# A change to a kernel

A Trainium2 kernel in raw Bass for eight cores. Each change is traced through the code before it is run; then its result is given, and at the end why.

## The inputs

From the reference program:

~~~python
D_MODEL = 1024
BATCH = 4
SEQ = 4096
DEPTH = 1
N_Q_HEADS = 16
N_KV_HEADS = 4
HEAD_DIM = 64
Q_WIDTH = N_Q_HEADS * HEAD_DIM
KV_WIDTH = N_KV_HEADS * HEAD_DIM
WINDOW = 128
BLOCK = 128
GMLP_WIDTH = 1024
GMLP_GROUPS = 8
GMLP_GROUP_DIM = GMLP_WIDTH // GMLP_GROUPS
CHUNK = 128
D_FF = 4 * D_MODEL
LN_EPS = 1e-5
DEEPNORM_ALPHA = (2 * DEPTH) ** 0.25
DEEPNORM_BETA = (8 * DEPTH) ** -0.25
IN_SPLITS = (Q_WIDTH, KV_WIDTH, KV_WIDTH, 2 * GMLP_WIDTH, D_MODEL, D_MODEL)
IN_WIDTH = sum(IN_SPLITS)
kernel_name = "hybrid_swa_gmlp_gated_deepnorm"
def setup_inputs(seed: int = 0) -> dict:
    key = jax.random.key(seed)
    ks = jax.random.split(key, 18)
    f32 = jnp.float32
    L = DEPTH
    def nrm(k, shape, s):
        return jax.random.normal(k, shape, f32) * s
    return {
        "x": jax.random.normal(ks[0], (BATCH, SEQ, D_MODEL), f32),
        "w_in": nrm(ks[1], (L, D_MODEL, IN_WIDTH), D_MODEL ** -0.5),
        "b_in": nrm(ks[2], (L, IN_WIDTH), 0.02),
        "attn_sinks": nrm(ks[3], (L, N_Q_HEADS), 0.5),
        "gmlp_ln_g": 1.0 + nrm(ks[4], (L, GMLP_WIDTH), 0.05),
        "gmlp_ln_b": nrm(ks[5], (L, GMLP_WIDTH), 0.02),
        "gmlp_w_s": nrm(ks[6], (L, GMLP_GROUPS, CHUNK, CHUNK), CHUNK ** -0.5),
        "gmlp_b_s": 1.0 + nrm(ks[7], (L, GMLP_GROUPS, CHUNK), 0.1),
        "w_branch_attn": nrm(ks[8], (L, Q_WIDTH, D_MODEL), Q_WIDTH ** -0.5),
        "w_branch_gmlp": nrm(ks[9], (L, GMLP_WIDTH, D_MODEL), GMLP_WIDTH ** -0.5),
        "w_out": nrm(ks[10], (L, D_MODEL, D_MODEL), DEEPNORM_BETA * D_MODEL ** -0.5),
        "ln1_g": 1.0 + nrm(ks[11], (L, D_MODEL), 0.05),
        "ln1_b": nrm(ks[12], (L, D_MODEL), 0.02),
        "w_up": nrm(ks[13], (L, D_MODEL, D_FF), D_MODEL ** -0.5),
        "w_down": nrm(ks[14], (L, D_FF, D_MODEL), DEEPNORM_BETA * D_FF ** -0.5),
        "ln2_g": 1.0 + nrm(ks[15], (L, D_MODEL), 0.05),
        "ln2_b": nrm(ks[16], (L, D_MODEL), 0.02),
    }
~~~

## The kernel

This version passes the check below. Parts that the changes do not touch are left out, as marked.

~~~python
import contextlib
import numpy as np
import concourse.bass as bass
import concourse.mybir as mybir
from concourse.bass_utils import run_bass_kernel_spmd
F32 = mybir.dt.float32
BF16 = mybir.dt.bfloat16
AF = mybir.ActivationFunctionType
ALU = mybir.AluOpType
AX = mybir.AxisListType
D = 1024
SEQ = 4096
BATCH = 4
NCORES = 8
TOK = 2048
NB = 8
G = NB * 128
NG = TOK // G
NSLOT = 6
ALPHA = 2.0 ** 0.25
EPS = 1e-5
IN_W = 5632
DFF = 4096
NEG = -1.0e30
class Buf:
    __slots__ = ("name", "last_w", "readers")
    def __init__(self, name):
        self.name = name
        self.last_w = None
        self.readers = []
class Op:
    __slots__ = ("eng", "fn", "deps", "dma", "chan", "ndma", "signal", "ev_sem", "ev_val", "cost", "table", "alt")
    def __init__(self, eng, fn, dma, chan, ndma):
        self.eng = eng
        self.fn = fn
        self.deps = set()
        self.dma = dma
        self.chan = chan
# ... lines 39 to 45 left out
ENGS = ("pe", "act", "dve", "pool", "sp")
class Prog:
    def __init__(self, nc, same_engine_sync=True):
        self.nc = nc
        self.ops = {e: [] for e in ENGS}
        self.same_engine_sync = same_engine_sync
    def op(self, eng, fn, reads=(), writes=(), dma=False, chan=None, ndma=1):
        o = Op(eng, fn, dma, chan, ndma)
        for b in reads:
            if b.last_w is not None:
                o.deps.add(b.last_w)
        for b in writes:
            if b.last_w is not None:
                o.deps.add(b.last_w)
            for r in b.readers:
                o.deps.add(r)
        for b in reads:
            b.readers.append(o)
        for b in writes:
            b.last_w = o
            b.readers = []
        o.deps.discard(o)
        if dma:
            if chan is None:
                chan = (list(writes) + list(reads))[0]
            o.chan = chan
        self.ops[eng].append(o)
        return o
    @staticmethod
    def alias_after(new_bufs, old_bufs):
        acc = []
        for b in old_bufs:
            if b.last_w is not None:
                acc.append(b.last_w)
            acc += b.readers
        for nb in new_bufs:
            nb.readers = nb.readers + acc
# ... lines 83 to 137 left out
    def build(self, final_waits=()):
# ... lines 139 to 165 left out
        with contextlib.ExitStack() as st:
            esem = {e: st.enter_context(nc.semaphore("s_" + e)) for e in ENGS if e != "sp"}
            csem = {id(c): st.enter_context(nc.semaphore("c_%d" % i)) for i, c in enumerate(chans)}
# ... lines 169 to 206 left out
            def _(eng):
                run("pe", eng)
            @block.scalar
            def _(eng):
                run("act", eng)
            @block.vector
            def _(eng):
                run("dve", eng)
            @block.gpsimd
            def _(eng):
                run("pool", eng)
            @block.sync
            def _(eng):
                run("sp", eng, tail=final_waits)
def build_program():
    nc = bass.Bass("TRN2", target_bir_lowering=False)
    def din(name, shape):
        return nc.dram_tensor(name, list(shape), F32, kind="ExternalInput").ap()
    NW = 33
# ... lines 226 to 238 left out
    amask0_d = din("amask0", [128, 256])
    ident_d = din("ident", [128, 128])
    y_d = nc.dram_tensor("y", [TOK, D], F32, kind="ExternalOutput").ap()
    with contextlib.ExitStack() as st:
        def sb(name, shape, dt=F32):
            return st.enter_context(nc.sbuf_tensor(name, list(shape), dt))
        P = Prog(nc)
        xT = sb("xT_s", [128, 8 * (G + 128)], BF16)
        xp = {"h": xT[:, 0:1024].rearrange("p (k t) -> p k t", k=8),
              0: xT[:, 1024:5120].rearrange("p (k t) -> p k t", k=8), 1: xT[:, 5120:9216].rearrange("p (k t) -> p k t", k=8)}
        reg1 = sb("reg1", [128, 8192], F32)
        reg2 = sb("reg2", [128, 2, 8, 512], BF16)
        reg3 = sb("reg3", [128, 2, 8, 512], BF16)
        reg4 = sb("reg4", [128, 2, 8, 512], BF16)
        VW = 66
        KD = 4 * (G + 128)
        regK = sb("regK", [128, KD + (NB + 1) * 4 * VW], BF16)
        ring = [sb("ring%d" % i, [128, 4096], BF16) for i in range(NSLOT)]
        scr = sb("scr", [128, 12, 512], F32)
        lnbuf = sb("lnbuf", [128, 2, 1024], F32)
        Cg = sb("Cg", [128, 8, 128], F32)
        wsTb = sb("wsTb", [128, 8, 128], BF16)
        masks = sb("masks", [128, 2, 256], F32)
        ablk = sb("ablk", [128, 2, 4, 256], BF16)
        bcol = sb("bcol_s", [128, 52])
        hgate = sb("hgate", [128, 16])
        brow = sb("brow_s", [128, 256])
        identb = sb("identb", [128, 128], BF16)
        sinks = sb("sinks_s", [128, 16])
        negsink = sb("negsink", [128, 16])
        negsk4 = sb("negsk4", [128, 4])
        mhalf = sb("mhalf", [128, 1])
        NST = 4
        lst = sb("lst", [128, NST, 16])
        fin = sb("fin", [128, 24])
        B_fin = Buf("fin")
        amx = sb("amx", [128, 3, 8])
        bes = sb("bes", [128, 3, 32])
        den = sb("den", [128, 2, 8])
        ps = st.enter_context(nc.psum_tensor("ps", [128, 8, 512], F32))
        r1b = reg1[:].bitcast(BF16)
        uT = r1b[:, 8192:16384].rearrange("p (e t) -> p e t", e=8)
        vln = r1b[:, 0:8192].rearrange("p (b f) -> p b f", b=NB)
        mixb = reg1[:].rearrange("p (h e t) -> p h e t", h=2, e=8)
        x1 = reg1[:].rearrange("p (b f) -> p b f", b=NB)
        sgT = reg2
        x1T = reg2
        attnT = reg3
        qT = reg4
        mixT = reg4
        hreg = [reg3, reg4]
        kdT = regK[:, 0:KD].rearrange("p (h t) -> p h t", h=4)
        Vaug = regK[:, KD:].rearrange("p (b h w) -> p b h w", b=NB + 1, h=4)
        rK32 = regK[:, 0:6144].bitcast(F32)
        xres = [rK32[:, i * 1024:(i + 1) * 1024] for i in range(3)]
        bzv = rK32[:, 0:1024]
        B_ps = [Buf("ps%d" % i) for i in range(8)]
        B_h = [Buf("h%d" % i) for i in range(12)]
        B_ring = [[Buf("ring%d" % i)] for i in range(NSLOT)]
        B_st = [Buf("st%d" % i) for i in range(NST)]
        B_amx = [Buf("amx%d" % i) for i in range(3)]
        B_bes = [Buf("bes%d" % i) for i in range(3)]
        B_den = [Buf("den%d" % i) for i in range(2)]
        B_ablk = [Buf("ablk%d" % i) for i in range(2)]
        B_ln = Buf("ln")
        C = {n: Buf(n) for n in ("bcol", "hgate", "brow", "ident", "sinks", "wsT", "tril", "Cg", "wsTb", "masks", "mhalf", "ones", "warm")}
        def h2(i):
            return scr[:, i:i + 2, :].rearrange("p a n -> p (a n)"), [B_h[i], B_h[i + 1]]
        def h1(i):
            return scr[:, i, :], [B_h[i]]
        cyc = {}
        def rot(name, n):
            v = cyc.get(name, 0)
            cyc[name] = (v + 1) % n
            return v
        pool = {"banks": list(range(8)), "i": 0}
        def set_banks(banks):
            pool["banks"] = banks
            pool["i"] = 0
        spb = {"i": 0}
        def sbank():
            spb["i"] ^= 1
            return 6 + spb["i"]
        def bank():
            b = pool["banks"][pool["i"] % len(pool["banks"])]
            pool["i"] += 1
            return b
        def bank2():
            while pool["banks"][pool["i"] % len(pool["banks"])] % 2:
                pool["i"] += 1
            b = bank()
            bank()
            return b
        def flat2(b):
            return ps[:, b:b + 2, :].rearrange("p b n -> p (b n)")
        def timed(o, cost, table=None):
            o.cost = cost
            o.table = table
            return o
        def width(ap):
            n = 1
            for d_ in ap.shape[1:]:
                n *= d_
            return n
        def dve_cost(ap):
            return 0.17 + width(ap) / 940.0
        def tt(out, in0, in1, op, R, W, eng="dve"):
            return timed(P.op(eng, lambda e: e.tensor_tensor(out=out, in0=in0, in1=in1, op=op), reads=R, writes=W), dve_cost(out))
        def stt(out, in0, scalar, in1, op0, op1, R, W):
            return timed(P.op("dve", lambda e: e.scalar_tensor_tensor(out=out, in0=in0, scalar=scalar, in1=in1, op0=op0, op1=op1),
                              reads=R, writes=W), dve_cost(out))
        def ts(out, in0, s1, op0, R, W, s2=None, op1=None):
            if op1 is None:
                return timed(P.op("dve", lambda e: e.tensor_scalar(out=out, in0=in0, scalar1=s1, scalar2=None, op0=op0), reads=R, writes=W), dve_cost(out))
            return timed(P.op("dve", lambda e: e.tensor_scalar(out=out, in0=in0, scalar1=s1, scalar2=s2, op0=op0, op1=op1), reads=R, writes=W),
                         0.17 + width(out) / 1500.0)
        def act(out, in_, func, R, W, bias=0.0, scale=1.0):
            tab = "gelu" if func == AF.Gelu_apprx_tanh else "exp" if func == AF.Exp else None
            return timed(P.op("act", lambda e: e.activation(out=out, in_=in_, func=func, bias=bias, scale=scale), reads=R, writes=W),
                         0.28 + width(out) / 1120.0, tab)
        def either(out, in_, R, W, bias=None):
            func, b_ = (AF.Copy, 0.0) if bias is None else (AF.Identity, bias)
            o = timed(P.op("act", lambda e: e.activation(out=out, in_=in_, func=func, bias=b_, scale=1.0), reads=R, writes=W),
                      0.28 + width(out) / 1120.0)
            if bias is None:
                o.alt = (lambda e: e.tensor_copy(out=out, in_=in_), 0.17 + width(out) / 1500.0)
            else:
                o.alt = (lambda e: e.tensor_scalar(out=out, in0=in_, scalar1=bias, scalar2=None, op0=ALU.add), dve_cost(out))
            return o
        def cp(out, in_, R, W):
            return timed(P.op("dve", lambda e: e.tensor_copy(out=out, in_=in_), reads=R, writes=W), 0.17 + width(out) / 1500.0)
        def ld(dst, src, W, after=()):
            o = timed(P.op("sp", lambda e: e.dma_start(out=dst, in_=src), writes=W, dma=True), width(dst) / 600.0)
            o.deps.update(after)
            return o
        def mm8(out, lhs, rhs, R, W):
            pairs = [(lhs(k), rhs(k)) for k in range(8)]
            def f(e):
                r = None
                for k, (a, b) in enumerate(pairs):
                    r = e.matmul(out, lhsT=a, rhs=b, start=(k == 0), stop=(k == 7))
                return r
            return timed(P.op("pe", f, reads=R, writes=W), 8 * 0.216 * width(out) / 512)
        stream = []
        for g in range(NG):
            stream += [(g, "zv", 0), (g, "zv", 1), (g, "zu", 0), (g, "zu", 1), (g, "kv", 0), (g, "q", 0), (g, "q", 1)]
            stream += [(g, "gb", i) for i in range(4)]
            stream += [(g, "ga", i) for i in range(4)]
            stream += [(g, "o", 0), (g, "o", 1)]
# ... lines 388 to 391 left out
        def ring_pump():
            while rs["free"] and rs["next"] < len(stream):
                cid, i = stream[rs["next"]], rs["next"] % NW
                rs["next"] += 1
                s = rs["free"].pop(0)
                rs["where"][cid] = s
                new = Buf("ringn")
                Prog.alias_after([new], B_ring[s])
                B_ring[s] = [new]
                timed(P.op("pool", (lambda i, s: lambda e: e.dma_start(out=ring[s][:, :], in_=wst_d[i]))(i, s), writes=[new], dma=True,
                           chan=ring_chan[s]), 6.7)
        ring_chan = [Buf("ringc%d" % i) for i in range(NSLOT)]
        def acquire(cid):
            ring_pump()
            s = rs["where"][cid]
            return ring[s], B_ring[s]
        def w8(cid):
            s, b = acquire(cid)
            return s[:, :].rearrange("p (k n) -> p k n", k=8), b
        def w8p(cid, hf):
            s, b = acquire(cid)
            return s[:, hf * 2048:(hf + 1) * 2048].rearrange("p (k n) -> p k n", k=8), b
        def release(cid):
            s = rs["where"].pop(cid)
            rs["free"].append(s)
            ring_pump()
        B_x = {"h": [Buf("xh")], 0: [Buf("x0_%d" % i) for i in range(4)], 1: [Buf("x1")]}
        def load_x(g, part):
            src = xh_d[g] if part == "h" else xt_d[2 * g + part]
            timed(P.op("pool", lambda e: e.dma_start(out=xp[part].rearrange("p k t -> p (k t)"), in_=src),
                       writes=B_x[part], dma=True, chan=B_x[part][0]), 1.7 if part == "h" else 6.7)
        B_bzv = Buf("bzv")
        B_cst = Buf("cst")
# ... lines 425 to 443 left out
        B_ring[0] = [Buf("r0_%d" % i) for i in range(8)]
        def first(dst, src, i, n, B):
            timed(P.op("pool", lambda e: e.dma_start(out=dst[:, i * n:(i + 1) * n], in_=src[:, i * n:(i + 1) * n]),
                       writes=[B[i]], dma=True), 1.75 * n / 1024)
# ... lines 448 to 458 left out
        def fb(e):
            e.matmul(ps[:, 6, :], lhsT=ones1, rhs=rowz[:, 0:512], start=True, stop=True)
            return e.matmul(ps[:, 7, :], lhsT=ones1, rhs=rowz[:, 512:1024], start=True, stop=True)
# ... lines 462 to 468 left out
        ones = r3f[:, 1280:1344].bitcast(BF16)
        B_tri, B_idf = Buf("tri"), Buf("idf")
        def load_consts(after):
            ld(t2, trilT_d[:, :], [B_tri], after)
            ld(t01, wsT_d.rearrange("p g t -> p (g t)"), [B_cst], after)
            ld(idf, ident_d[:, :], [B_idf], after)
            ld(Cg[:].rearrange("p g t -> p (g t)"), bs_d[:, :], [C["Cg"]], after)
        def load_more_consts(after):
            ld(brow[:], brow_d[:, :], [C["brow"]], after)
            ld(masks[:, 0, :], amask_d[:, :], [C["masks"]], after)
            ld(sinks[:], sinks_d[:, :], [C["sinks"]], after)
            ld(masks[:, 1, :], amask0_d[:, :], [C["masks"]], after)
        def prepare_consts():
            tt(wsTb[:], t01.rearrange("p (g t) -> p g t", g=8), t2.unsqueeze(1).broadcast_to([128, 8, 128]), ALU.mult,
               [B_cst, B_tri], [C["wsTb"]])
            cp(identb[:], idf, [B_idf], [C["ident"]])
            P.op("dve", lambda e: e.memset(ones, 1.0), writes=[C["ones"]])
        def spatial_bias():
            b = bank2()
            def fC(e):
                e.matmul(ps[:, b, :], lhsT=ones, rhs=wsTb[:, 0:4, :].rearrange("p g t -> p (g t)"), start=True, stop=True)
                return e.matmul(ps[:, b + 1, :], lhsT=ones, rhs=wsTb[:, 4:8, :].rearrange("p g t -> p (g t)"), start=True, stop=True)
            timed(P.op("pe", fC, reads=[C["ones"], C["wsTb"]], writes=[B_ps[b], B_ps[b + 1]]), 0.45)
            for gi in range(8):
                stt(Cg[:, gi, :], ps[:, b + gi // 4, (gi % 4) * 128:(gi % 4 + 1) * 128], bcol[:, 40 + gi:41 + gi], Cg[:, gi, :],
                    ALU.mult, ALU.add, [B_ps[b + gi // 4], C["bcol"], C["Cg"]], [C["Cg"]])
        def prepare_sinks():
            ts(negsink[:], sinks[:], -1.0, ALU.mult, [C["sinks"]], [C["sinks"]])
            P.op("dve", lambda e: e.tensor_reduce(out=negsk4[:], in_=negsink[:].rearrange("p (h j) -> p h j", h=4), axis=AX.X, op=ALU.min),
                 reads=[C["sinks"]], writes=[C["sinks"]])
        def load_ln(idx, after=()):
            ld(lnbuf[:], lnrep_d[:, 2 * idx:2 * idx + 2, :], [B_ln], after)
        def ln_stats(src, R, eps, halves=(0, 1), s=None):
            if s is None:
                s = rot("st", NST)
            t, b = lst[:, s, :], B_st[s]
            for h in halves:
                timed(P.op("dve", (lambda h: lambda e: e.bn_stats(out=t[:, h * 6:h * 6 + 6], in_=src[:, h * 512:(h + 1) * 512]))(h), reads=R, writes=[b]), 0.79)
            if 1 in halves:
                timed(P.op("dve", lambda e: e.bn_aggr(out=t[:, 12:14], in_=t[:, 0:12]), reads=[b], writes=[b]), 0.31)
                ts(t[:, 14:15], t[:, 13:14], eps, ALU.add, [b], [b])
                timed(P.op("pool", lambda e: e.tensor_tensor(out=t[:, 15:16], in0=t[:, 14:15], in1=mhalf[:, 0:1], op=ALU.pow),
                           reads=[b, C["mhalf"]], writes=[b]), 1.3)
            return s
        def pipeline(n, stages, skew, hook=None):
            for t in range(n + max(skew)):
                for fn, sk in zip(stages, skew):
                    if 0 <= t - sk < n:
                        fn(t - sk)
                if hook is not None:
                    hook(t)
        out_ops = []
        def group(g, prev, bzv_buf):
# ... lines 522 to 541 left out
            def zv_evac(blk, b2):
                zt, bzt = h2(6 + 2 * rot("zt", 3))
                tt(zt, flat2(b2), bzv, ALU.add, [B_ps[b2], B_ps[b2 + 1], B_bzv], bzt)
                act(zt, zt, AF.Gelu_apprx_tanh, bzt, bzt)
                zc[blk] = (zt, bzt)
            def zv_A(blk):
                b2 = bank2()
                xb4, xs = xp[blk // 4], slice(blk % 4 * 128, blk % 4 * 128 + 128)
                mm8(ps[:, b2, :].rearrange("p (h n) -> p h n", h=2), lambda k: xb4[:, k, xs], lambda k: wz[0][:, k, :, :], bz0 + B_x[blk // 4], [B_ps[b2]])
                mm8(ps[:, b2 + 1, :], lambda k: xb4[:, k, xs], lambda k: wz[1][:, k, :], bz1 + B_x[blk // 4], [B_ps[b2 + 1]])
                zv_evac(blk, b2)
            def zv_B(blk):
                zt, bzt = zc[blk]
                zc[blk] = (zt, bzt, ln_stats(zt, bzt, EPS))
            def zv_C(blk):
                zt, bzt, s = zc[blk]
                t = lst[:, s, :]
                ts(vln[:, blk, :], zt, t[:, 12:13], ALU.subtract, bzt + [B_st[s]], [B_vln[blk]], t[:, 15:16], ALU.mult)
            def zv_part(th, half, kps, quarter=None):
                for kp in kps:
                    def fz(e, kp=kp):
                        r = None
                        for k in (2 * kp, 2 * kp + 1):
                            for b4 in range(4):
                                lhs, out = xp[th][:, k, b4 * 128:b4 * 128 + 128], ps[:, 4 * half + b4, :]
                                if quarter is not None:
                                    r = e.matmul(out[:, quarter * 256:quarter * 256 + 256], lhsT=lhs, rhs=wz0[:, k, quarter, :], start=(k == 0), stop=(k == 7))
                                elif half == 0:
                                    r = e.matmul(out.rearrange("p (h n) -> p h n", h=2), lhsT=lhs, rhs=wz0[:, k, :, :], start=(k == 0), stop=(k == 7))
                                else:
                                    r = e.matmul(out, lhsT=lhs, rhs=wz1[:, k, :], start=(k == 0), stop=(k == 7))
                        return r
# ... lines 574 to 576 left out
            def zv_take(th, half):
                for b4 in range(4):
                    if half == 0:
                        zc[th * 4 + b4] = h2(4 + 2 * b4)
                    zt, bzt = zc[th * 4 + b4]
                    hs = slice(half * 512, half * 512 + 512)
                    tt(zt[:, hs], ps[:, 4 * half + b4, :], bzv[:, hs], ALU.add, [B_ps[4 * half + b4], B_bzv], [bzt[half]])
                    if half == 1:
                        act(zt, zt, AF.Gelu_apprx_tanh, bzt, bzt)
# ... lines 586 to 613 left out
            def zu(e_, th):
                w, bw = w8((g, "zu", e_ // 4))
                b = bank()
                mm8(ps[:, b, :], lambda k: w[:, k, (e_ % 4) * 128:(e_ % 4 + 1) * 128], lambda k: xp[th][:, k, :],
                    bw + B_x[th], [B_ps[b]])
                act(uT[:, e_, th * 512:(th + 1) * 512], ps[:, b, :], AF.Gelu_apprx_tanh, [B_ps[b], C["bcol"]], [B_uT[e_][th]],
                    bias=bcol[:, 8 + e_:9 + e_])
# ... lines 621 to 623 left out
                def f(e):
                    r = None
                    for b4 in range(4):
                        r = e.matmul(ps[:, b, b4 * 128:(b4 + 1) * 128], lhsT=vln[:, th * 4 + b4, gi * 128:(gi + 1) * 128], rhs=wsTb[:, gi, :],
                                     start=True, stop=True)
                    return r
# ... lines 630 to 634 left out
            for e_ in range(8):
                for th in range(2):
                    zu(e_, th)
                    if rest and e_ * 2 + th >= 2:
                        rest.pop(0)()
                if e_ % 4 == 3:
                    release((g, "zu", e_ // 4))
# ... lines 642 to 645 left out
            B_V = [Buf("V") for _ in range(NB + 2)]
            B_kv = [b_ for row in B_kd for b_ in row] + B_V
            Prog.alias_after(B_kv, [B_bzv])
            wkv, bkv = w8((g, "kv", 0))
            for c_ in range(2):
                for ip, (part, t0, n) in enumerate((("h", 0, 128), (0, 128, 512), (1, 640, 512))):
                    b = bank()
                    mm8(ps[:, b, 0:n], lambda k: wkv[:, k, c_ * 128:(c_ + 1) * 128], lambda k: xp[part][:, k, :], bkv + B_x[part], [B_ps[b]])
                    for half in range(2):
                        hk = 2 * c_ + half
                        pr = slice(half * 64, half * 64 + 64)
                        po = slice(64 - half * 64, 128 - half * 64)
                        for i, pd in enumerate((pr, po)):
                            act(kdT[pd, hk, t0:t0 + n], ps[pr, b, 0:n], AF.Identity, [B_ps[b], C["bcol"]], [B_kd[hk][ip + 3 * i]], bias=bcol[pr, 48 + hk:49 + hk])
                if c_ == 0:
                    for e_ in (4, 5):
                        for th in range(2):
                            spatial(e_, th)
            P.op("pool", lambda e: e.memset(Vaug[:, :, :, 64:65], 1.0), writes=[B_V[NB + 1]])
            for b0 in (0, 1, 3, 5, 7):
                if b0 in (1, 5):
                    for th in range(2):
                        spatial(6 + b0 // 5, th)
                nb_ = 1 if b0 == 0 else 2
                b = bank()
                def fv(e, b0=b0, nb_=nb_, b=b):
                    r = None
                    for i in range(nb_):
                        src, c0 = (xp["h"], 0) if b0 == 0 else (xp[(b0 - 1) // 4], (b0 + i - 1) % 4 * 128)
                        for k in range(8):
                            r = e.matmul(ps[:, b, i * 256:(i + 1) * 256], lhsT=src[:, k, c0:c0 + 128], rhs=wkv[:, k, 256:512],
                                         start=(k == 0), stop=(k == 7))
                    return r
                timed(P.op("pe", fv, reads=bkv + (B_x["h"] if b0 == 0 else B_x[0] if b0 < 5 else B_x[1]), writes=[B_ps[b]]), 0.87 * nb_)
                tt(Vaug[:, b0:b0 + nb_, :, 0:64], ps[:, b, 0:nb_ * 256].rearrange("p (b h d) -> p b h d", b=nb_, h=4),
                   brow[:].rearrange("p (h d) -> p h d", h=4).unsqueeze(1).broadcast_to([128, nb_, 4, 64]), ALU.add,
                   [B_ps[b], C["brow"]], B_V[b0:b0 + nb_])
            release((g, "kv", 0))
            B_q = [[Buf("q") for _ in range(2)] for _ in range(8)]
            B_at = [Buf("at0"), Buf("at1")]
            if prev is None:
                Prog.alias_after(B_at, [B_cst, B_tri, B_idf, C["ones"]])
            else:
                for th in range(2):
                    Prog.alias_after([B_at[th]], prev["h"][0][th])
                    Prog.alias_after([b_[th] for b_ in B_q], prev["h"][1][th])
            B_mb = [[Buf("mb") for _ in range(2)] for _ in range(8)]
            for th in range(2):
                Prog.alias_after([m[th] for m in B_mb], B_vln if th == 0 else [b for u in B_uT for b in u])
            B_mT = [Buf("mT0"), Buf("mT1")]
            gate = {}
            def q_unit(e_, th):
                w, bw = w8((g, "q", e_ // 4))
                b = bank()
                mm8(ps[:, b, :], lambda k: w[:, k, (e_ % 4) * 128:(e_ % 4 + 1) * 128], lambda k: xp[th][:, k, :],
                    bw + B_x[th], [B_ps[b]])
                either(qT[:, th, e_, :], ps[:, b, :], [B_ps[b], C["bcol"]], [B_q[e_][th]], bcol[:, e_:e_ + 1])
            def gate_unit(kind, e_, th):
                w, bw = w8p((g, kind, e_ // 2), 0)
                b = bank()
                mm8(ps[:, b, :], lambda k: w[:, k, (e_ % 2) * 128:(e_ % 2 + 1) * 128], lambda k: xp[th][:, k, :],
                    bw + B_x[th], [B_ps[b]])
                tg, btg = h1(9 + rot("tg", 3))
                c0 = (0 if kind == "ga" else 8) + e_
                act(tg, ps[:, b, :], AF.Tanh, [B_ps[b], C["hgate"]], btg, bias=hgate[:, c0:c0 + 1], scale=0.5)
                gate[kind, e_, th] = (tg, btg)
            def branch_unit(kind, e_, th):
                w, bw = w8p((g, kind, e_ // 2), 1)
                b = bank()
                src, bs_ = (sgT, B_sg[th]) if kind == "gb" else (attnT, B_at[th])
                mm8(ps[:, b, :], lambda k: w[:, k, (e_ % 2) * 128:(e_ % 2 + 1) * 128], lambda k: src[:, th, k, :], bw + [bs_], [B_ps[b]])
                tg, btg = gate.pop((kind, e_, th))
                if kind == "gb":
                    stt(mixb[:, th, e_, :], tg, 1.0, ps[:, b, :], ALU.add, ALU.mult, btg + [B_ps[b]], [B_mb[e_][th]])
                else:
                    stt(tg, tg, 1.0, ps[:, b, :], ALU.add, ALU.mult, btg + [B_ps[b]], btg)
                    tt(mixT[:, th, e_, :], tg, mixb[:, th, e_, :], ALU.add, btg + [B_mb[e_][th]], [B_mT[th]])
            if prev is None:
                prepare_sinks()
            for e_ in range(8):
                q_unit(e_, 0)
            dense = []
            qs = [lambda e_=e_: q_unit(e_, 1) for e_ in range(8)]
            def rel(cid):
                return lambda: release(cid)
            gbs = []
            for e_ in range(8):
                for th in range(2):
                    gbs.append([lambda e_=e_, th=th: gate_unit("gb", e_, th)])
                    gbs.append([lambda e_=e_, th=th: branch_unit("gb", e_, th)])
                if e_ % 2 == 1:
                    gbs[-1].append(rel((g, "gb", e_ // 2)))
            gas = []
            for e_ in range(8):
                gas.append([lambda e_=e_: gate_unit("ga", e_, 0)])
                gas.append([lambda e_=e_: branch_unit("ga", e_, 0)])
            for i, q_ in enumerate(qs):
                dense.append([q_] if i < 7 else [q_, rel((g, "q", 0)), rel((g, "q", 1))])
                dense.append(gbs.pop(0))
            dense += gbs
            set_banks([5, 6, 7])
            units = [(th, hk, b) for th in range(2) for hk in range(4) for b in range(4)]
            NU = len(units)
            cx = [dict() for _ in units]
            def att_S(t):
                th, hk, bb = units[t]
                blk = th * 4 + bb
                def f(e):
                    r = None
                    for cb in range(2):
                        for b_ in range(2):
                            hq = hk * 4 + cb * 2 + b_
                            base = (hq % 2) * 64
                            r = e.matmul(ps[:, b_, cb * 256:(cb + 1) * 256], lhsT=qT[base:base + 64, th, hq // 2, bb * 128:(bb + 1) * 128],
                                         rhs=kdT[base:base + 64, hk, blk * 128:blk * 128 + 256], start=True, stop=True)
                    return r
                P.op("pe", f, reads=[B_q[2 * hk][th], B_q[2 * hk + 1][th]] + B_kd[hk], writes=[B_ps[0], B_ps[1]]).cost = 0.5
                ms, bms = h2(2 * rot("ms", 2))
                mi = 1 if (g == 0 and blk == 0) else 0
                ai = (t // 4) % 3
                mx = amx[:, ai, :]
# ... lines 767 to 771 left out
                stt(mx[:, 4 + bb:5 + bb], mx[:, bb:bb + 1], -0.125, negsk4[:, hk:hk + 1], ALU.mult, ALU.min, [B_amx[ai], C["sinks"]], [B_amx[ai]])
                pt, bpt = h1(4 + rot("P", 3))
                p16 = pt.bitcast(BF16)
                act(p16, ms, AF.Exp, bms + [B_amx[ai]], bpt, bias=mx[:, 4 + bb:5 + bb], scale=0.125)
                cx[t].update(p16=p16, bpt=bpt)
                if bb == 3:
                    bt = bes[:, ai, :]
                    P.op("pool", lambda e: e.tensor_tensor(
                        out=bt[:, 0:16].rearrange("p (b j) -> p b j", b=4), in0=negsink[:, hk * 4:hk * 4 + 4].unsqueeze(1).broadcast_to([128, 4, 4]),
                        in1=mx[:, 4:8].unsqueeze(2).broadcast_to([128, 4, 4]), op=ALU.subtract), reads=[B_amx[ai], C["sinks"]], writes=[B_bes[ai]])
                    act(bt[:, 16:32], bt[:, 0:16], AF.Exp, [B_bes[ai]], [B_bes[ai]], scale=-1.0)
            def att_T(t):
                c = cx[t]
                b = 2 + rot("ptb", 2)
                PTp = ps[:, b, :].bitcast(BF16).rearrange("p (j c q) -> p j c q", j=4, c=2)
                def f(e):
                    r = None
                    for j in range(4):
                        pj = (j % 2) * 2 + j // 2
                        for cc in range(2):
                            r = e.transpose(out=PTp[:, j, cc, :], in_=c["p16"][:, pj * 256 + cc * 128:pj * 256 + (cc + 1) * 128], identity=identb[:])
                    return r
                timed(P.op("pe", f, reads=c["bpt"] + [C["ident"]], writes=[B_ps[b]]), 0.45)
                pts, bpts = h1(7 + rot("PT", 2))
                c["pts"] = pts.bitcast(BF16).rearrange("p (j c q) -> p j c q", j=4, c=2)
                c["bpts"] = bpts
                either(pts.bitcast(BF16), ps[:, b, :].bitcast(BF16), [B_ps[b]], bpts)
            def att_V(t):
                th, hk, bb = units[t]
                blk = th * 4 + bb
                c = cx[t]
                Ov = ps[:, 4, 0:512].rearrange("p (j w) -> p j w", w=128)
                def f(e):
                    r = None
                    for j in range(4):
                        for cc in range(2):
                            r = e.matmul(Ov[:, j, 0:65], lhsT=c["pts"][:, j, cc, :], rhs=Vaug[:, blk + cc, hk, 0:65], start=(cc == 0), stop=(cc == 1))
                    return r
                timed(P.op("pe", f, reads=c["bpts"] + [B_V[blk], B_V[blk + 1], B_V[NB + 1]], writes=[B_ps[4]]), 0.25)
                c["Ov"] = Ov
            def att_C(t):
                th, hk, bb = units[t]
                c = cx[t]
                ai = (t // 4) % 3
                di = t % 2
                d = den[:, di, :]
                Ov = c["Ov"]
                tt(d[:, 0:4], Ov[:, :, 64:65].rearrange("p j o -> p (j o)"), bes[:, ai, 16 + bb * 4:20 + bb * 4], ALU.add, [B_ps[4], B_bes[ai]], [B_den[di]])
                P.op("dve", lambda e: e.reciprocal(out=d[:, 4:8], in_=d[:, 0:4]), reads=[B_den[di]], writes=[B_den[di]])
                bi = (t // 4) % 2
                tt(ablk[:, bi, bb, :].rearrange("p (j d) -> p j d", j=4), Ov[:, :, 0:64], d[:, 4:8].unsqueeze(2).broadcast_to([128, 4, 64]), ALU.mult,
                   [B_ps[4], B_den[di]], [B_ablk[bi]])
            def att_A(t):
                th, hk, bb = units[t]
                if bb != 3:
                    return
                bi = (t // 4) % 2
                b = 2 + rot("ptb", 2)
                AT = ps[:, b, :].bitcast(BF16).rearrange("p (e q) -> p e q", e=2)
                def f(e):
                    r = None
                    for e2 in range(2):
                        for b4 in range(4):
                            r = e.transpose(out=AT[:, e2, b4 * 128:(b4 + 1) * 128], in_=ablk[:, bi, b4, e2 * 128:(e2 + 1) * 128], identity=identb[:])
                    return r
                timed(P.op("pe", f, reads=[B_ablk[bi], C["ident"]], writes=[B_ps[b]]), 0.45)
                either(attnT[:, th, 2 * hk:2 * hk + 2, :], AT, [B_ps[b]], [B_at[th]])
            SK = 5
            NT = NU + SK
            todo = dense + gas
            per = len(dense + gas[:6]) / NT
            done = 0
            for t in range(NT):
                if 0 <= t - 4 < NU:
                    att_C(t - 4)
                if t < NU:
                    att_S(t)
                nxt = min(int(round((t + 1) * per)), len(todo))
                part = todo[done:nxt]
# ... lines 851 to 861 left out
                        f_()
                if 0 <= t - 3 < NU:
                    att_V(t - 3)
                if t == NU:
                    for th in range(2):
                        Prog.alias_after([B_mT[th]], [b_[th] for b_ in B_q])
            todo = todo[done:]
            B_xr = [Buf("xr%d" % i) for i in range(3)]
            Prog.alias_after(B_xr, B_kv)
            B_x1 = [Buf("x1_%d" % b) for b in range(NB)]
            B_x1T = [Buf("x1T%d" % b) for b in range(NB)]
            Prog.alias_after(B_x1T, B_sg)
            load_ln(0, [B_at[0].last_w])
            def load_xres(blk):
                row0 = g * G + blk * 128
                ld(xres[blk % 3], x_d[row0:row0 + 128, :], [B_xr[blk % 3]])
            for blk in range(3):
                load_xres(blk)
            set_banks(list(range(8)))
            for it in todo:
                for f_ in it:
                    f_()
            Prog.alias_after(B_x1[0:4], [m[0] for m in B_mb])
            oc = [dict() for _ in range(NB)]
            def o_A(blk):
                th, bb = blk // 4, blk % 4
                b2 = bank2()
                for half in range(2):
                    w, bw = w8((g, "o", half))
                    mm8(ps[:, b2 + half, :], lambda k: mixT[:, th, k, bb * 128:(bb + 1) * 128], lambda k: w[:, k, :], bw + [B_mT[th]], [B_ps[b2 + half]])
                r1, br1 = h2(2 * rot("r1", 3))
                stt(r1, xres[blk % 3], 2.0 * ALPHA, flat2(b2), ALU.mult, ALU.add, [B_xr[blk % 3], B_ps[b2], B_ps[b2 + 1]], br1)
                if blk + 3 < NB:
                    load_xres(blk + 3)
                oc[blk] = (r1, br1, ln_stats(r1, br1, 4.0 * EPS))
            def ln_affine(r, br, s, out, bout):
                t = lst[:, s, :]
                stt(r, r, t[:, 12:13], lnbuf[:, 0, :], ALU.subtract, ALU.mult, br + [B_st[s], B_ln], br)
                stt(out, r, t[:, 15:16], lnbuf[:, 1, :], ALU.mult, ALU.add, br + [B_st[s], B_ln], bout)
            def o_B(blk):
                r1, br1, s = oc[blk]
                ln_affine(r1, br1, s, x1[:, blk, :], [B_x1[blk]])
            def o_K(blk):
                xb, bxb = h1(6 + rot("xb", 3))
                either(xb.bitcast(BF16), x1[:, blk, :], [B_x1[blk]], bxb)
                oc[blk] = (xb.bitcast(BF16), bxb)
            def o_C(blk):
                th, bb = blk // 4, blk % 4
                xb, bxb = oc[blk]
                b = bank()
                XT = ps[:, b, :].bitcast(BF16).rearrange("p (e t) -> p e t", e=8)
                def f(e):
                    r = None
                    for e_ in range(8):
                        r = e.transpose(out=XT[:, e_, :], in_=xb[:, e_ * 128:(e_ + 1) * 128], identity=identb[:])
                    return r
                timed(P.op("pe", f, reads=bxb + [C["ident"]], writes=[B_ps[b]]), 0.45)
                either(x1T[:, th, :, bb * 128:(bb + 1) * 128], XT, [B_ps[b]], [B_x1T[blk]])
            B_hT = [[[Buf("hT") for _ in range(2)] for _ in range(16)] for _ in range(2)]
            def up_unit(fh, fi, th):
                fidx = fh * 16 + fi
                w, bw = w8((g, "up", fidx // 4))
                b = bank()
                mm8(ps[:, b, :], lambda k: w[:, k, (fidx % 4) * 128:(fidx % 4 + 1) * 128], lambda k: x1T[:, th, k, :], bw + B_x1T[th * 4:th * 4 + 4], [B_ps[b]])
                sq, bsq = h1(9 + rot("sq", 3))
                act(sq, ps[:, b, :], AF.Square, [B_ps[b]], bsq)
                stt(hreg[fi // 8][:, th, fi % 8, :], ps[:, b, :], 0.0, sq, ALU.is_gt, ALU.mult, [B_ps[b]] + bsq, [B_hT[fh][fi][th]])
            for e_ in range(8):
                gate_unit("ga", e_, 1)
                if 2 <= e_ < 6:
                    o_K(e_ - 2)
                branch_unit("ga", e_, 1)
                if e_ % 2 == 1:
                    release((g, "ga", e_ // 2))
                if 0 <= e_ < 4:
                    o_A(e_)
                if 1 <= e_ < 5:
                    o_B(e_ - 1)
                if 3 <= e_ < 7:
                    o_C(e_ - 3)
            Prog.alias_after(B_x1[4:8], [m[1] for m in B_mb])
            if g + 1 < NG:
                load_x(g + 1, 0)
                load_x(g + 1, 1)
                load_x(g + 1, "h")
            ups = [(fi, th) for th in range(2) for fi in range(16)]
            for th in range(2):
                Prog.alias_after([B_hT[0][fi][th] for fi in range(8)], [B_at[th]])
            Prog.alias_after([B_hT[0][fi][0] for fi in range(8, 16)], [B_mT[0]])
            for t in range(4, 12):
                if t < 10:
                    for _ in range(2):
                        up_unit(0, *ups.pop(0))
                if t < NB:
                    o_A(t)
                    if t == 7:
                        release((g, "o", 0))
                        release((g, "o", 1))
                        Prog.alias_after([B_hT[0][fi][1] for fi in range(8, 16)], [B_mT[1]])
                if 0 <= t - 5 < 4 and t >= 5:
                    o_B(t - 1)
                    o_K(t - 1)
                if t >= 10:
                    for _ in range(2):
                        up_unit(0, *ups.pop(0))
                if 4 <= t - 3 < NB:
                    o_C(t - 3)
            B_bzn = None
            if g + 1 < NG:
                B_bzn = Buf("bzv")
                Prog.alias_after([B_bzn], B_xr)
                ld(bzv, bzv_d[:, :], [B_bzn])
            def mlp(fh, ups):
                if fh == 1:
                    ups = [(fi, th) for fi in range(16) for th in range(2)]
                    for fi in range(16):
                        for th in range(2):
                            Prog.alias_after([B_hT[1][fi][th]], [B_hT[0][fi][th]])
                    load_ln(1)
                for fi, th in ups:
                    up_unit(fh, fi, th)
                    if fi % 4 == 3 and th == 1:
                        release((g, "up", fh * 4 + fi // 4))
                dsl = [acquire((g, "dn", fh * 4 + i)) for i in range(4)]
                wd = [s[:, :].rearrange("p (f n) -> p f n", f=4) for s, _ in dsl]
                dc = [dict() for _ in range(NB)]
                def dmm(blk, b2, quarter, halves):
                    th, bb = blk // 4, blk % 4
                    def f(e):
                        r = None
                        for fi in range(quarter * 4, quarter * 4 + 4):
                            for half in halves:
                                r = e.matmul(ps[:, b2 + half, :], lhsT=hreg[fi // 8][:, th, fi % 8, bb * 128:(bb + 1) * 128],
                                             rhs=wd[quarter][:, fi % 4, half * 512:(half + 1) * 512], start=(fi == 0), stop=(fi == 15))
                        return r
                    o = P.op("pe", f, reads=dsl[quarter][1] + [B_hT[fh][fi][th] for fi in range(quarter * 4, quarter * 4 + 4)],
                             writes=[B_ps[b2 + h] for h in halves])
                    o.cost = 0.864 * len(halves)
                def dcol(blk, bk, c0, n):
                    th, bb = blk // 4, blk % 4
                    def f(e):
                        r = None
                        for fi in range(16):
                            r = e.matmul(ps[:, bk, 0:n], lhsT=hreg[fi // 8][:, th, fi % 8, bb * 128:(bb + 1) * 128],
                                         rhs=wd[fi // 4][:, fi % 4, c0:c0 + n], start=(fi == 0), stop=(fi == 15))
                        return r
                    timed(P.op("pe", f, reads=[b_ for _, bs_ in dsl for b_ in bs_] + [B_hT[fh][fi][th] for fi in range(16)], writes=[B_ps[bk]]),
                          16 * 0.216 * n / 512)
                def d_A(blk):
# ... lines 1011 to 1075 left out
        P.build(final_waits=out_ops)
    mybir.codegen_inst_isa_subclasses(nc)
    return nc
def _rep(v, n=128):
    return np.ascontiguousarray(np.broadcast_to(np.asarray(v, np.float32)[None], (n,) + tuple(np.shape(v))))
# ... lines 1081 to 1107 left out
    ident = f(np.eye(128, dtype=np.float32))
    def tile(w, c0, n):
        return np.transpose(w[:, c0:c0 + n].reshape(-1, 128, n), (1, 0, 2)).reshape(128, -1)
# ... lines 1111 to 1127 left out
        bi, half = c // 2, c % 2
# ... lines 1129 to 1146 left out
        bi, half = c // 2, c % 2
# ... lines 1148 to 1150 left out
~~~

## The check

Each version is built for the chip and then run in the instruction-level simulator with its race detector on. The run must end, and the outputs must be finite and agree with the reference within bounds. A version can fail by a data race, a semaphore race, a deadlock, NaN or inf, wrong values, a read of memory that it has not written, or a refusal by the build. The simulator fills memory that was never written with NaN and refuses most reads of bytes that still belong to an earlier tile.

## Change 1, to the kernel above

~~~diff
--- before.py
+++ after.py
@@ -259,7 +259,7 @@
         Cg = sb("Cg", [128, 8, 128], F32)
         wsTb = sb("wsTb", [128, 8, 128], BF16)
         masks = sb("masks", [128, 2, 256], F32)
-        ablk = sb("ablk", [128, 2, 4, 256], BF16)
+        ablk = sb("ablk", [128, 2, 2, 4, 128], BF16)
         bcol = sb("bcol_s", [128, 52])
         hgate = sb("hgate", [128, 16])
         brow = sb("brow_s", [128, 256])
@@ -282,7 +282,7 @@
         mixb = reg1[:].rearrange("p (h e t) -> p h e t", h=2, e=8)
         x1 = reg1[:].rearrange("p (b f) -> p b f", b=NB)
         sgT = reg2
-        x1T = reg2
+        x1T = reg2[:].rearrange("p h e t -> p (h e t)").rearrange("p (b e t) -> p b e t", b=NB, e=8)
         attnT = reg3
         qT = reg4
         mixT = reg4
@@ -300,6 +300,7 @@
         B_bes = [Buf("bes%d" % i) for i in range(3)]
         B_den = [Buf("den%d" % i) for i in range(2)]
         B_ablk = [Buf("ablk%d" % i) for i in range(2)]
+        B_tp = [Buf("tp%d" % i) for i in range(5)]
         B_ln = Buf("ln")
         C = {n: Buf(n) for n in ("bcol", "hgate", "brow", "ident", "sinks", "wsT", "tril", "Cg", "wsTb", "masks", "mhalf", "ones", "warm")}
         def h2(i):
@@ -367,6 +368,8 @@
             return o
         def cp(out, in_, R, W):
             return timed(P.op("dve", lambda e: e.tensor_copy(out=out, in_=in_), reads=R, writes=W), 0.17 + width(out) / 1500.0)
+        def turn(dst, src, R, W, chan):
+            timed(P.op("sp", lambda e: e.dma_start_transpose(out=dst, in_=src), reads=R, writes=W, dma=True, chan=chan), 3.1)
         def ld(dst, src, W, after=()):
             o = timed(P.op("sp", lambda e: e.dma_start(out=dst, in_=src), writes=W, dma=True), width(dst) / 600.0)
             o.deps.update(after)
@@ -682,12 +685,12 @@
                    [B_ps[b], C["brow"]], B_V[b0:b0 + nb_])
             release((g, "kv", 0))
             B_q = [[Buf("q") for _ in range(2)] for _ in range(8)]
-            B_at = [Buf("at0"), Buf("at1")]
+            B_at = [[Buf("at") for _ in range(4)] for _ in range(2)]
             if prev is None:
-                Prog.alias_after(B_at, [B_cst, B_tri, B_idf, C["ones"]])
+                Prog.alias_after(B_at[0] + B_at[1], [B_cst, B_tri, B_idf, C["ones"]])
             else:
                 for th in range(2):
-                    Prog.alias_after([B_at[th]], prev["h"][0][th])
+                    Prog.alias_after(B_at[th], prev["h"][0][th])
                     Prog.alias_after([b_[th] for b_ in B_q], prev["h"][1][th])
             B_mb = [[Buf("mb") for _ in range(2)] for _ in range(8)]
             for th in range(2):
@@ -712,8 +715,8 @@
             def branch_unit(kind, e_, th):
                 w, bw = w8p((g, kind, e_ // 2), 1)
                 b = bank()
-                src, bs_ = (sgT, B_sg[th]) if kind == "gb" else (attnT, B_at[th])
-                mm8(ps[:, b, :], lambda k: w[:, k, (e_ % 2) * 128:(e_ % 2 + 1) * 128], lambda k: src[:, th, k, :], bw + [bs_], [B_ps[b]])
+                src, bs_ = (sgT, [B_sg[th]]) if kind == "gb" else (attnT, B_at[th])
+                mm8(ps[:, b, :], lambda k: w[:, k, (e_ % 2) * 128:(e_ % 2 + 1) * 128], lambda k: src[:, th, k, :], bw + bs_, [B_ps[b]])
                 tg, btg = gate.pop((kind, e_, th))
                 if kind == "gb":
                     stt(mixb[:, th, e_, :], tg, 1.0, ps[:, b, :], ALU.add, ALU.mult, btg + [B_ps[b]], [B_mb[e_][th]])
@@ -819,23 +822,16 @@
                 tt(d[:, 0:4], Ov[:, :, 64:65].rearrange("p j o -> p (j o)"), bes[:, ai, 16 + bb * 4:20 + bb * 4], ALU.add, [B_ps[4], B_bes[ai]], [B_den[di]])
                 P.op("dve", lambda e: e.reciprocal(out=d[:, 4:8], in_=d[:, 0:4]), reads=[B_den[di]], writes=[B_den[di]])
                 bi = (t // 4) % 2
-                tt(ablk[:, bi, bb, :].rearrange("p (j d) -> p j d", j=4), Ov[:, :, 0:64], d[:, 4:8].unsqueeze(2).broadcast_to([128, 4, 64]), ALU.mult,
+                tt(ablk[:, bi, :, bb, :].rearrange("p e (j d) -> p e j d", j=2), Ov[:, :, 0:64].rearrange("p (e j) d -> p e j d", e=2),
+                   d[:, 4:8].rearrange("p (e j) -> p e j", e=2).unsqueeze(3).broadcast_to([128, 2, 2, 64]), ALU.mult,
                    [B_ps[4], B_den[di]], [B_ablk[bi]])
             def att_A(t):
                 th, hk, bb = units[t]
                 if bb != 3:
                     return
                 bi = (t // 4) % 2
-                b = 2 + rot("ptb", 2)
-                AT = ps[:, b, :].bitcast(BF16).rearrange("p (e q) -> p e q", e=2)
-                def f(e):
-                    r = None
-                    for e2 in range(2):
-                        for b4 in range(4):
-                            r = e.transpose(out=AT[:, e2, b4 * 128:(b4 + 1) * 128], in_=ablk[:, bi, b4, e2 * 128:(e2 + 1) * 128], identity=identb[:])
-                    return r
-                timed(P.op("pe", f, reads=[B_ablk[bi], C["ident"]], writes=[B_ps[b]]), 0.45)
-                either(attnT[:, th, 2 * hk:2 * hk + 2, :], AT, [B_ps[b]], [B_at[th]])
+                turn(attnT[:, th, 2 * hk:2 * hk + 2, :].rearrange("p e (b q) -> p (e b) q", b=4),
+                     ablk[:, bi].rearrange("p e b c -> p (e b c)"), [B_ablk[bi]], [B_at[th][hk]], B_tp[bi])
             SK = 5
             NT = NU + SK
             todo = dense + gas
@@ -871,7 +867,7 @@
             B_x1 = [Buf("x1_%d" % b) for b in range(NB)]
             B_x1T = [Buf("x1T%d" % b) for b in range(NB)]
             Prog.alias_after(B_x1T, B_sg)
-            load_ln(0, [B_at[0].last_w])
+            load_ln(0, [B_at[0][3].last_w])
             def load_xres(blk):
                 row0 = g * G + blk * 128
                 ld(xres[blk % 3], x_d[row0:row0 + 128, :], [B_xr[blk % 3]])
@@ -908,37 +904,28 @@
             def o_C(blk):
                 th, bb = blk // 4, blk % 4
                 xb, bxb = oc[blk]
-                b = bank()
-                XT = ps[:, b, :].bitcast(BF16).rearrange("p (e t) -> p e t", e=8)
-                def f(e):
-                    r = None
-                    for e_ in range(8):
-                        r = e.transpose(out=XT[:, e_, :], in_=xb[:, e_ * 128:(e_ + 1) * 128], identity=identb[:])
-                    return r
-                timed(P.op("pe", f, reads=bxb + [C["ident"]], writes=[B_ps[b]]), 0.45)
-                either(x1T[:, th, :, bb * 128:(bb + 1) * 128], XT, [B_ps[b]], [B_x1T[blk]])
+                turn(x1T[:, blk], xb, bxb, [B_x1T[blk]], B_tp[2 + blk % 3])
             B_hT = [[[Buf("hT") for _ in range(2)] for _ in range(16)] for _ in range(2)]
             def up_unit(fh, fi, th):
                 fidx = fh * 16 + fi
                 w, bw = w8((g, "up", fidx // 4))
                 b = bank()
-                mm8(ps[:, b, :], lambda k: w[:, k, (fidx % 4) * 128:(fidx % 4 + 1) * 128], lambda k: x1T[:, th, k, :], bw + B_x1T[th * 4:th * 4 + 4], [B_ps[b]])
+                mm8(ps[:, b, :].rearrange("p (a t) -> p a t", a=4), lambda k: w[:, k, (fidx % 4) * 128:(fidx % 4 + 1) * 128],
+                    lambda k: x1T[:, th * 4:th * 4 + 4, k, :], bw + B_x1T[th * 4:th * 4 + 4], [B_ps[b]])
                 sq, bsq = h1(9 + rot("sq", 3))
                 act(sq, ps[:, b, :], AF.Square, [B_ps[b]], bsq)
                 stt(hreg[fi // 8][:, th, fi % 8, :], ps[:, b, :], 0.0, sq, ALU.is_gt, ALU.mult, [B_ps[b]] + bsq, [B_hT[fh][fi][th]])
             for e_ in range(8):
+                if e_ < 4:
+                    o_A(e_)
                 gate_unit("ga", e_, 1)
-                if 2 <= e_ < 6:
-                    o_K(e_ - 2)
+                if 1 <= e_ < 5:
+                    o_B(e_ - 1)
+                    o_K(e_ - 1)
+                    o_C(e_ - 1)
                 branch_unit("ga", e_, 1)
                 if e_ % 2 == 1:
                     release((g, "ga", e_ // 2))
-                if 0 <= e_ < 4:
-                    o_A(e_)
-                if 1 <= e_ < 5:
-                    o_B(e_ - 1)
-                if 3 <= e_ < 7:
-                    o_C(e_ - 3)
             Prog.alias_after(B_x1[4:8], [m[1] for m in B_mb])
             if g + 1 < NG:
                 load_x(g + 1, 0)
@@ -946,26 +933,21 @@
                 load_x(g + 1, "h")
             ups = [(fi, th) for th in range(2) for fi in range(16)]
             for th in range(2):
-                Prog.alias_after([B_hT[0][fi][th] for fi in range(8)], [B_at[th]])
+                Prog.alias_after([B_hT[0][fi][th] for fi in range(8)], B_at[th])
             Prog.alias_after([B_hT[0][fi][0] for fi in range(8, 16)], [B_mT[0]])
-            for t in range(4, 12):
-                if t < 10:
-                    for _ in range(2):
-                        up_unit(0, *ups.pop(0))
+            for t in range(4, 9):
                 if t < NB:
                     o_A(t)
                     if t == 7:
                         release((g, "o", 0))
                         release((g, "o", 1))
                         Prog.alias_after([B_hT[0][fi][1] for fi in range(8, 16)], [B_mT[1]])
-                if 0 <= t - 5 < 4 and t >= 5:
+                for _ in range(1 + t % 2):
+                    up_unit(0, *ups.pop(0))
+                if t >= 5:
                     o_B(t - 1)
                     o_K(t - 1)
-                if t >= 10:
-                    for _ in range(2):
-                        up_unit(0, *ups.pop(0))
-                if 4 <= t - 3 < NB:
-                    o_C(t - 3)
+                    o_C(t - 1)
             B_bzn = None
             if g + 1 < NG:
                 B_bzn = Buf("bzv")
~~~

### Trace

1. The hunks in order.
- `ablk` becomes [128, 2, 2, 4, 128]; same bytes.
- `x1T` becomes a block-major view of reg2, [128, 8 blocks, 8 e, 128].
- `B_tp`: five new DMA channels.
- `turn`: a `dma_start_transpose` on SP.
- `B_at` becomes 2 x 4 Bufs, and its aliases and `branch_unit` follow.
- `att_C` writes the new `ablk` layout. `att_A` drops eight PE transposes, a bank and an evacuation, and calls `turn`.
- `load_ln` waits on `B_at[0][3].last_w`.
- `o_C` becomes a `turn` on channels 2 to 4.
- `up_unit` reads `x1T` block-major into a [128,4,128] PSUM view.
- The two output loops are reordered; the second runs t = 4..8.

2. `ablk` geometry. `att_C` writes `ablk[:, bi, :, bb, :]`, [128, 2, 128], split as (j d) with j=2, d=64, giving [128,2,2,64]. `Ov[:, :, 0:64]` is [128,4,64] split (e j), and the reciprocal becomes [128,2,2] with a zero-stride last dim. Head j lands in e = j//2 at column (j%2)*64. The old column was j*64, and the old transpose took e2*128 onward, so the head placement is identical. Only one tensor input lies in PSUM, and the output is SBUF bf16.

3. The attention transpose. The source `ablk[:, bi]` flattens to [128, 1024] in order e, b, c. The destination `attnT[:, th, 2*hk:2*hk+2, :]` has e stride 512 and b stride 128, so (e b) merges into eight blocks of stride 128. Read blockwise, out[c, (e b), q] = in[q, (e b) c], which puts column c of block (e, b) on partition c and token b*128+q. The old code placed `ablk[:, bi, b4, e2*128:...]` transposed at `AT[:, e2, b4*128:...]`, the same place.

4. Is this transpose legal? The Trainium skill's DMA page asks for HWDGE issue, an SBUF destination, a 2-byte dtype, partitions in multiples of 16, and 32-byte alignment. SP issues, both sides are bf16, there are 128 partitions, and offsets are multiples of 256 bytes. The dtype is not cast. The blockwise reading of a 3-D output is taken from the shapes; the Trainium skill does not give the builder call's signature, which leaves some doubt.

5. Could two transposing streams meet? The DMA page warns that transposes in flight from different streams silently corrupt each other. Every call goes through `turn`, whose engine is "sp". The Pool DMAs seen are plain `dma_start` loads, so there is one transposing stream, and neither remote writes nor collectives appear.

6. Can a transpose read `ablk` while it is overwritten? `turn` reads `[B_ablk[bi]]`, entering its readers. Units 0..3 use bi 0, 4..7 use bi 1, 8..11 use bi 0 again. `att_C(8)` writes `B_ablk[0]` and so depends on the first DMA as a reader. The call to `att_A` lies in left-out lines 851-861, unchanged by the diff, so it is emitted where it was.

7. Semaphores: two DMAs in flight on one channel could let a wait pass early. On `B_tp[0]`, the transpose of units 8..11 depends on `att_C(8..11)`, which waited for that of units 0..3. Thus the earlier one has fully landed before the next issues. Across groups the first `att_C` of the next group has the same dependency.

For `o_C`, the channel is 2 + blk % 3. Blocks 0 and 3 share a channel, and `rot("xb", 3)` gives them the same slot, so `o_K(3)` waits for the transpose of block 0 as reader of `B_h`. In group 1 the rotation starts at 8 % 3 = 2: block 0 uses slot 8 with channel 2, whose last DMA was group 0's block 6 from slot 6. Is that one complete? Group 0's `up_unit(…, th=1)` reads `B_x1T[4:8]` on PE and waits for block 6. Group 1's block-0 transpose is aliased after `B_sg`, whose readers are group 1's later PE units. The chain orders it.

8. `B_at` coverage. Each hk writes two e rows: hk 0 rows 0..1, hk 3 rows 6..7, disjoint. A `ga` branch reads all eight rows of a half and lists all four Bufs through `bw + bs_`. For th 0 the last transpose follows unit 15, near t = 20. `dense` has 40 items and `per` is 46/37, so the first `ga` item comes near t = 32, after those writers. For th 1 the branches follow the loop. `load_ln` asks for the hk 3 writer, already set, and all its dependencies are earlier operations.

9. `x1T`. Block blk covers elements blk*1024 to blk*1024+1023, so blocks 0..3 fill the first 4096 elements, exactly half th 0 of `sgT`. Each block is aliased after all of `B_sg`. `turn(x1T[:, blk], xb, …)` takes [128,1024] into [128,8,128]: x1T[p, e, t] = xb[t, e*128+p]. `up_unit` slices `x1T[:, th*4:th*4+4, k, :]`, [128,4,128], against the PSUM view with a=4; column a*128+t is the same token as before, and 512 fp32 is one bank.

10. First loop order. At e_=0, `o_A(0)` needs `mixT` half 0, finished by `todo`. Slots: four `ga` plus two `o` make six, with no earlier release needed than before. At e_=1, `o_B(0)`, `o_K(0)`, `o_C(0)` follow `o_A(0)`; at e_=4 block 3 completes. `oc[blk]` passes from r1 to xb in that order. r1 occupies scr slots 0..5, xb 6..8, tg 9..11, all tracked. Block 0..3 of `x1` is aliased after half-0 `mixb`, whose readers are already emitted.

11. Second loop. `ups` pops 1,2,1,2,1 at t = 4..8: seven units, fi 0..6 of th 0. They need `B_x1T[0:4]`, written by e_=4. fi 0..6 touches only `hreg[0]`, aliased after the four `B_at[0]` Bufs. `o_A` runs 4..7; `o_C` runs 4..7, the last at t=8. `ups` keeps 25 units for `mlp`, starting at fi 7; those for th 1 come after `o_C(7)` and after the t=7 alias to `B_mT[1]`. Ring releases fire only at th 1 with fi % 4 == 3, all four still inside `mlp`, and the `o` slots go at t=7.

12. Could SP stall in a cycle? SP carries `load_xres`, `load_ln` and the transposes. Each depends on operations emitted earlier, for example `load_xres(3)` on the `stt` of block 0. With queues in emission order no cycle forms. `schedule` and `run` are left out and are not guessed at.

13. Weighing. The riskiest new access is the asynchronous write of `x1T[:, blk]` with its read of `xb`. It closes through `reads=R, writes=W` in `turn`, matched by `B_x1T[th * 4:th * 4 + 4]` in `up_unit` and the `bxb` write in `o_K`. No fault follows from the printed lines. What remains open is the builder's acceptance of the 3-D transpose output, and any unseen use of `B_at`. The forecast is that the check is met.

Verdict before the run: it passes the check (chance of passing: 84 in 100).

### Result

The version passed the check.

## Why change 1 passed

A near version failed with a semaphore race:

~~~text
SemaphoreRace: DVE (I-8284) waits for semaphore $141 c_37 >= 64, which can be met by SP (I-10482) (incremented it to 64) and also by SP (I-10484) (incremented it to 80): on hardware the wait may pass after either.
~~~

From that version to this one (the hunks that bear on the fault; 3 others are left out):

~~~diff
--- before.py
+++ after.py
@@ -301,5 +301,5 @@
         B_den = [Buf("den%d" % i) for i in range(2)]
         B_ablk = [Buf("ablk%d" % i) for i in range(2)]
-        B_tp = [Buf("tp%d" % i) for i in range(2)]
+        B_tp = [Buf("tp%d" % i) for i in range(5)]
         B_ln = Buf("ln")
         C = {n: Buf(n) for n in ("bcol", "hgate", "brow", "ident", "sinks", "wsT", "tril", "Cg", "wsTb", "masks", "mhalf", "ones", "warm")}
@@ -686,10 +686,10 @@
             release((g, "kv", 0))
             B_q = [[Buf("q") for _ in range(2)] for _ in range(8)]
-            B_at = [Buf("at0"), Buf("at1")]
+            B_at = [[Buf("at") for _ in range(4)] for _ in range(2)]
             if prev is None:
-                Prog.alias_after(B_at, [B_cst, B_tri, B_idf, C["ones"]])
+                Prog.alias_after(B_at[0] + B_at[1], [B_cst, B_tri, B_idf, C["ones"]])
             else:
                 for th in range(2):
-                    Prog.alias_after([B_at[th]], prev["h"][0][th])
+                    Prog.alias_after(B_at[th], prev["h"][0][th])
                     Prog.alias_after([b_[th] for b_ in B_q], prev["h"][1][th])
             B_mb = [[Buf("mb") for _ in range(2)] for _ in range(8)]
@@ -832,5 +832,5 @@
                 bi = (t // 4) % 2
                 turn(attnT[:, th, 2 * hk:2 * hk + 2, :].rearrange("p e (b q) -> p (e b) q", b=4),
-                     ablk[:, bi].rearrange("p e b c -> p (e b c)"), [B_ablk[bi]], [B_at[th]], B_tp[0])
+                     ablk[:, bi].rearrange("p e b c -> p (e b c)"), [B_ablk[bi]], [B_at[th][hk]], B_tp[bi])
             SK = 5
             NT = NU + SK
@@ -905,5 +905,5 @@
                 th, bb = blk // 4, blk % 4
                 xb, bxb = oc[blk]
-                turn(x1T[:, blk], xb, bxb, [B_x1T[blk]], B_tp[1])
+                turn(x1T[:, blk], xb, bxb, [B_x1T[blk]], B_tp[2 + blk % 3])
             B_hT = [[[Buf("hT") for _ in range(2)] for _ in range(16)] for _ in range(2)]
             def up_unit(fh, fi, th):
~~~

The transposes are asynchronous SP DMAs, so the weak point is two of them in flight on one channel. The near version shows it.

There every attention transpose counted on `B_tp[0]`. Its write Buf `[B_at[th]]` chained transposes only within one `th`. The fourth (`th` 0, `hk` 3) brings the count to 64. The fifth (`th` 1, `hk` 0) brings it to 80, writes another Buf, and waits for nothing from the fourth. The DVE wait is likely that of unit 20, which rewrites `ablk[1]`. The message does not name the pair, but 64 and 80 fit. The near `B_tp[1]`, shared by all blocks, would probably race too; the message reports only this one semaphore.

In the passing version `B_tp[bi]` ties the channel to the `ablk` half. A later transpose on it reads data written by `att_C`, which had already waited, through `[B_ablk[bi]]`, for the earlier transpose. `B_tp[2 + blk % 3]` does the same for `xb`, because `rot("xb", 3)` gives blocks of one residue the same slot within a group.

The rule is in the Trainium skill's DMA page: use one semaphore per in-flight slot, since a shared count can be filled by the next DMA. The message agrees. Splitting `B_at` by `hk` removes the chain within a half, so the order of two transposes on one channel has to come from the reuse of its `ablk` half.

On a chip. No chip run of this version is shown, and a pass in the simulator leaves that open.

The trace in hindsight. The forecast was right. Step 7 decided it: it asked whether two DMAs share a channel in flight, and closed `B_tp[bi]` and `B_tp[2 + blk % 3]` by the slot reuse. The recounts agree: 40 `dense` items, `per` 46/37, the first `ga` item at t = 32, seven units in the second loop and 25 left, and group 1's block 0 in slot 8.



Step 8's "near t = 20" rests on the left-out skew of `att_A`. Step 7's chain from group 0 to group 1 rests partly on unseen `B_sg` lines. The pass settles, for the simulator, the doubt in steps 4 and 13 about the 3-D transpose output.

To carry over. When compute steps are replaced by DMAs that count on shared channels, check for each channel that a later DMA cannot issue until the wait on the earlier one has been met, or until the earlier one has completed, best by tying the channel to the buffer slot whose reuse forces that wait.
